# A change to a kernel

A Trainium2 kernel in raw Bass. Each change is traced through the code before it is run; then its result is given, and at the end why.

## The inputs

From the reference program:

~~~python
D_MODEL = 1024
BATCH = 1
SEQ = 512
DEPTH = 2
NORM_EPS = 1e-6
PLE_DIM = 256
D_FF = 2816
FFN_HALF = 0.5
BRANCH_WIDTH = D_MODEL // 2
N_BRANCHES = 3
MASK_VALUE = -1e30
ATTN_HEAD_DIM = 64
ATTN_HEADS = BRANCH_WIDTH // ATTN_HEAD_DIM
ATTN_KV_HEADS = ATTN_HEADS // 4
ATTN_GROUP = ATTN_HEADS // ATTN_KV_HEADS
WINDOW = 128
ATTN_BLOCK = 128
ATTN_SCALE = ATTN_HEAD_DIM ** -0.5
ATTN_IN = (ATTN_HEADS + 2 * ATTN_KV_HEADS) * ATTN_HEAD_DIM
RWKV_HEAD_DIM = 64
RWKV_HEADS = BRANCH_WIDTH // RWKV_HEAD_DIM
RWKV_W_RANK = 64
RWKV_A_RANK = 64
RWKV_G_RANK = 128
RWKV_GN_EPS = 64e-5
RWKV_DECAY_SCALE = math.exp(-0.5)
RWKV_WIDTHS = (BRANCH_WIDTH, BRANCH_WIDTH, BRANCH_WIDTH, RWKV_W_RANK, RWKV_A_RANK, RWKV_G_RANK)
RWKV_OFFSETS = tuple(int(o) for o in np.cumsum(RWKV_WIDTHS)[:-1])
RWKV_IN = sum(RWKV_WIDTHS)
HGRN_KEY_DIM = 128
HGRN_HEADS = BRANCH_WIDTH // HGRN_KEY_DIM
HGRN_VAL_DIM = BRANCH_WIDTH // HGRN_HEADS
HGRN_CHUNK = 64
HGRN_IN = 4 * BRANCH_WIDTH
~~~

The reference program's inputs, by name, type and shape:

~~~text
x: float32 [1, 512, 1024]
p: float32 [2, 1, 512, 256]
ffn1_norm: float32 [2, 1024]
ffn1_w_gate: float32 [2, 1024, 2816]
ffn1_w_up: float32 [2, 1024, 2816]
ffn1_w_down: float32 [2, 2816, 1024]
mix_norm: float32 [2, 1024]
w_in: float32 [2, 1024, 7680]
attn_sinks: float32 [2, 8]
rwkv_mu: float32 [2, 1792]
rwkv_w0: float32 [2, 512]
rwkv_w_up: float32 [2, 64, 512]
rwkv_a0: float32 [2, 512]
rwkv_a_up: float32 [2, 64, 512]
rwkv_g_up: float32 [2, 128, 512]
rwkv_k_k: float32 [2, 512]
rwkv_k_a: float32 [2, 512]
rwkv_r_k: float32 [2, 8, 64]
rwkv_ln_w: float32 [2, 512]
rwkv_ln_b: float32 [2, 512]
hgrn_lb: float32 [2, 512]
hgrn_norm: float32 [2, 128]
w_branch: float32 [2, 3, 512, 1024]
w_o: float32 [2, 1024, 1024]
ffn2_norm: float32 [2, 1024]
ffn2_w_gate: float32 [2, 1024, 2816]
ffn2_w_up: float32 [2, 1024, 2816]
ffn2_w_down: float32 [2, 2816, 1024]
ple_norm: float32 [2, 1024]
ple_w_gate: float32 [2, 1024, 1024]
ple_w_proj: float32 [2, 256, 1024]
final_norm: float32 [1024]
~~~

## The kernel

This version passes the check below. Parts that the changes do not touch are left out, as marked.

~~~python
from contextlib import ExitStack
import numpy as np
import concourse.bass as bass
from concourse import mybir
F32 = mybir.dt.float32
F32R = mybir.dt.float32r
I32 = mybir.dt.int32
ALU = mybir.AluOpType
ACT = mybir.ActivationFunctionType
AX = mybir.AxisListType
P = 128
SEQ = 512
# ... lines 13 to 16 left out
KD = D // P
# ... lines 18 to 20 left out
HD = 64
C = SEQ // HD
PAIRS = 4
# ... lines 24 to 30 left out
Z_Q, Z_K, Z_V = 0, 4, 5
Z_R, Z_RK, Z_RV, Z_WA, Z_G = 6, 10, 14, 18, 19
Z_HQ, Z_HF, Z_HI, Z_HO = 20, 24, 28, 32
Z_GATE, Z_TILES = 36, 60
Y_A, Y_B, Y_C = 0, 4, 8
W_BUF = KD * P
class Signal:
    def __init__(self, sem, ahead=1):
        self.sem, self.ahead = sem, ahead
    def at(self, n):
        return n + self.ahead
class Turns:
# ... lines 43 to 47 left out
    def nth(self, layer, section, lap, k=1):
        return layer * self.total + lap * self.per[section] + (self.base[section] + k)
SECTIONS = [("f1a_up", HALF_TILES[0], 1, (1, 1)), ("f1a_down", 4, 2, (1, 1)), ("f1b_up", HALF_TILES[1], 1, (1, 1)), ("f1b_down", 4, 2, (1, 1)),
            ("in_ab", 10, 1, (1, 1)), ("in_c", 4, 2, (1, 1, 1, 1)), ("in_gates", 4, 3, (2, 2, 1, 1)),
            ("merge", 4, 3, (1, 1, 1, 1, 1, 1)), ("w_o", 4, 1, (1, 1)),
# ... lines 53 to 77 left out
           "bonus_g"]
RW_DVE = (["dk", "k", "dr", "r", "dv", "v", "cs", "ka", "kp", "rk", "kmax", "krs", "kk", "b", "kq", "bh", "bonus", "kh",
           "NT_0", "NT_1", "X_0", "X_1", "A2T_0", "A2T_1"]
          + [f"{w}{l}_{h}" for l in _LV[:-1] for w in ("T", "XT", "X") for h in (0, 1)]
          + [f"{w}{LEVELS - 2}_{h}" for w in ("T", "XT") for h in (0, 1)]
          + ["B1T_0", "B1T_1", "B2T_0", "B2T_1", "R2", "M00", "M01", "M10", "MT"] + [f"Z{c}" for c in range(1, C)]
# ... lines 84 to 90 stand in the diff
HG_DVE = (["fl", "f", "bsum"] + [f"{x}_{j}" for j in (0, 1) for x in ("m0", "m1", "mx", "max")]
          + [f"{x}_{j}" for j in (0, 1) for x in ("den", "rec", "probs")] + ["d0", "d1"]
          + [x for l in range(LEVELS) for x in (f"d{l + 2}" if l + 2 < LEVELS else ("qb", "dend")[l + 2 - LEVELS], f"att{l}")]
          + ["S1", f"att{LEVELS}", "S2", "S3", "orec", "on", "y"])
LY_DVE = ["zero", "mt_zero", "dwa", "wa", "dg", "g", "att_zero"]
LY_ACT = ["tanh", "sigmoid", "lora_wa", "lora_g", "k00", "k01", "k10", "k11", "v"]
LY_PE = ["v"]
MASK_STEPS = 53
def step(table, n, name):
    return n * len(table) + (table.index(name) + 1)
def pe_mark(ins, signal, table, name, order):
    order.append(name)
    return ins.then_inc(signal.sem, 1)
def build_trunk(nc, d, out):
    ctx = ExitStack()
    with ctx:
        def sb(name, shape, dt=F32, scope=ctx):
            return scope.enter_context(nc.sbuf_tensor(name, shape, dt))
        def signal(name, ahead=1):
            return Signal(ctx.enter_context(nc.semaphore(name)), ahead)
# ... lines 111 to 131 left out
        before = sb("before", [P, P])
# ... lines 133 to 138 left out
        eye64 = sb("eye64", [P, HD])
        sinks = sb("sinks", [P, DEPTH * 8])
        lb = sb("lb", [P, DEPTH * PAIRS])
# ... lines 142 to 187 left out
        y_ = cs
# ... lines 189 to 195 left out
        zq = sb("zq", [P, SEQ], F32, hg)
        qs = sb("qs", [P, SEQ], F32, hg)
# ... lines 198 to 201 left out
        hz = sb("hz", [P, 4, SEQ], F32, hg)
        fg = sb("fg", [P, SEQ], F32, hg)
        logf = sb("logf", [P, SEQ], F32, hg)
# ... lines 205 to 207 left out
        hog = sb("hog", [P, SEQ], F32, hg)
# ... lines 209 to 216 left out
        ho = sb("ho", [P, SEQ], F32, hg)
# ... lines 218 to 254 left out
        yd = nc.dram_tensor("y_scratch", (12, P, SEQ), F32, kind="Internal").ap()
# ... lines 256 to 295 left out
        hz_in = dma_signal("hz_in")
        zq_in = dma_signal("zq_in")
        ya_out, yb_out, yc_out = dma_signal("ya_out"), dma_signal("yb_out"), dma_signal("yc_out")
# ... lines 299 to 309 left out
        w_dve = signal("rwkv_vector", len(RW_DVE))
        h_pe = signal("hgrn_products", len(HG_PE))
        h_act = signal("hgrn_scalar", len(HG_ACT))
        h_pool = signal("hgrn_pool", len(HG_POOL))
        h_dve = signal("hgrn_vector", len(HG_DVE))
# ... lines 315 to 330 left out
        def kview(w, k0, nk):
            return w[k0 * P:(k0 + nk) * P, :].rearrange("(k p) n -> p k n", p=P)
        block = ctx.enter_context(nc.Block())
        @block.sync
        def _(sp):
            for L in range(DEPTH):
                for name, n in ROWS:
                    src = d[name][L] if name != "rwkv_r_k" else d[name][L].rearrange("h k -> (h k)")
                    sp.dma_start(rows[COL[name]:COL[name] + n, L, :],
                                 src.rearrange("(r c) -> r c", c=P)).then_inc(rows_in, 16)
                sp.dma_start(rows[LAYER_COLS:LAYER_COLS + 8, L, :],
                             d["final_norm"].rearrange("(r c) -> r c", c=P)).then_inc(rows_in, 16)
            sp.dma_start(sinks[:], d["attn_sinks"].rearrange("l h -> (l h)").partition_broadcast(P)).then_inc(sinks_in, 16)
            sp.dma_start(xin[:], d["x"][0].rearrange("(t p) c -> p t c", p=P)).then_inc(x_in, 16)
            def load(L, section, lap, k, slot, src, n):
                use = SLOT.nth(L, section, lap, k)
                dst = wraw[:, slot, 0:n].rearrange("p (k c) -> p k c", c=P)
                before = sp.snap(w_lo[slot].at(use - 1))
                sp.wait_ge(w_lo[slot].sem, before)
                sp.dma_start(dst, src).then_inc(landed[slot], 16)
            def ffn_loads(L, f):
                tile0 = 0
                for half, tiles in zip("ab", HALF_TILES):
                    with sp.Fori(0, tiles) as j:
                        cols_j = bass.ds(sp.snap(j * P + tile0 * P), P)
# ... lines 356 to 358 left out
                    with sp.Fori(0, KD // 2) as lap:
                        for i in range(2):
                            cols_m = bass.ds(sp.snap(lap * (2 * P) + i * P), P)
                            for s in (0, 1):
                                load(L, f"f{f}{half}_down", lap, i + 1, s,
                                     kview(d[f"ffn{f}_w_down"][L], tile0 + s * nk, nk)[:, :, cols_m], nk * P)
                    tile0 += tiles
            def mixer_loads(L):
                win = kview(d["w_in"][L], 0, KD)
                def in_tile(section, lap, q, tile):
                    load(L, section, lap, q // 2 + 1, q % 2, win[:, :, bass.ds(tile * P if isinstance(tile, int) else sp.snap(tile * P), P)], W_BUF)
                for q in range(2):
                    in_tile("in_ab", 0, q, Z_WA + q)
                with sp.Fori(1, 10) as lap:
                    for q in range(2):
                        in_tile("in_ab", lap, q, lap * 2 + (q - 2))
                sp.wait_ge(used[1].sem, used[1].at(SLOT.nth(L, "f1b_down", 3, 2)))
# ... lines 376 to 391 stand in the diff
                        load(L, "w_o", lap, 1, q, kview(d["w_o"][L], 0, KD)[:, :, cols_m], W_BUF)
            with sp.Fori(0, DEPTH) as L:
                ffn_loads(L, 1)
                mixer_loads(L)
                ffn_loads(L, 2)
                sp.wait_ge(used[1].sem, used[1].at(SLOT.nth(L, "f2b_down", 3, 2)))
                sp.dma_start(praw[:], d["p"][L, 0].rearrange("(t p) c -> p t c", p=P)).then_inc(p_in, 16)
                with sp.Fori(0, KD // 2) as lap:
                    for i in range(2):
                        cols_m = bass.ds(sp.snap(lap * (2 * P) + i * P), P)
                        load(L, "ple", lap, i + 1, 0, kview(d["ple_w_gate"][L], 0, KD)[:, :, cols_m], W_BUF)
                        load(L, "ple", lap, i + 1, 1, kview(d["ple_w_proj"][L], 0, 2)[:, :, cols_m], 2 * P)
            for t in range(TT):
                sp.wait_ge(out_copied.sem, 2 * t + 2)
                sp.dma_start(out[0, t * P:(t + 1) * P, :], fout[:, t, :]).then_inc(stored, 16)
            sp.wait_ge(stored, 16 * TT)
        @block.tensor
        def _(pe):
            for s in (*used, n_sum, p_turned, w_pe, h_pe, l_pe):
                pe.sem_inc(s.sem, s.ahead)
# ... lines 412 to 427 left out
            def chunk(L, section, lap, k, slot, nk, hi, lo, k0, b, first, last, between=None, event=None,
                      span=None):
                use = SLOT.nth(L, section, lap, k)
                k_from, k_to = span or (0, nk)
                if k_from == 0:
                    pe.wait_ge(w_lo[slot].sem, w_lo[slot].at(use))
                for i in range(k_from, k_to):
# ... lines 435 to 438 left out
                    pe.matmul(bank[b][:], wh, hi[:, k0 + i, :], start=first and i == 0, stop=False)
                    pe.matmul(bank[b][:], wh, lo[:, k0 + i, :], start=False, stop=False)
                    mm = pe.matmul(bank[b][:], wl, hi[:, k0 + i, :], start=False, stop=last and i == nk - 1)
# ... lines 442 to 445 left out
            def bank_free(L, section, lap, b, k=1):
                pe.wait_ge(read[b].sem, read[b].at(BANK[b].nth(L, section, lap, k) - 1))
# ... lines 448 to 469 left out
            def in_tile(L, section, lap, q, b, k=1, between=None, event=None, span=None):
                if span is None or span[0] == 0:
                    bank_free(L, section, lap, b, k)
                chunk(L, section, lap, q // 2 + 1, q % 2, KD, ghi, glo, 0, b, True, True, between, event, span)
            def rwkv_lap(L, lap):
# ... lines 475 to 477 left out
                G = lambda q, k0, k1, between=None: in_tile(L, "in_c", lap, q, q, 1, between, None, (k0, k1))
                W = lambda sig, table, name: pe.wait_ge(sig.sem, sig.at(step(table, n, name)))
# ... lines 480 to 484 left out
                pe.wait_ge(l_act.sem, l_act.at(step(LY_ACT, L, "lora_g")))
                pe.wait_ge(w_pool.sem, w_pool.at(step(RW_POOL, n - 1, "lora_g")))
                pe.wait_ge(w_dve.sem, w_dve.at(step(RW_DVE, n - 1, "yc")))
                pe.wait_ge(w_act.sem, w_act.at(step(RW_ACT, n - 1, "y_sd")))
# ... lines 489 to 567 left out
                W(w_dve, RW_DVE, "B1T_1")
                W(w_dve, RW_DVE, "B2T_0")
                for h in range(2):
                    for t in range(TT):
                        mm = pe.matmul(bank[6][h * HD:(h + 1) * HD, t * P:(t + 1) * P], PG[:, h, t, 0:HD], NT[:, h, t, :],
                                       start=True, stop=True)
                done(mm, "R2")
                for par in range(2):
                    b = bank[7] if par == 0 else bank[4]
                    tok = slice(par * 64, par * 64 + 64)
                    for h in range(2):
                        hc = slice(h * HD, (h + 1) * HD)
                        for t in range(TT):
                            pe.matmul(b[hc, t * HD:(t + 1) * HD], PG[tok, h, t, 0:HD], b_tok[tok, t, hc], start=True, stop=True)
                            o = b[hc, (TT + t) * HD:(TT + t + 1) * HD]
                            pe.matmul(o, k_tok[tok, t, hc], v_tok[tok, t, hc], start=True, stop=False)
                            mm = pe.matmul(o, b_tok[tok, t, hc], PG[tok, h, t, HD:P], start=False, stop=True)
                    done(mm, f"state_{par}")
                W(w_dve, RW_DVE, "B2T_1")
                W(w_dve, RW_DVE, "MT")
                def state_step(i):
                    c = i + 1
                    if c <= C - 2:
                        W(w_dve, RW_DVE, f"Z{c}")
                        done(pe.matmul(bank[5][:, c * HD:(c + 1) * HD], MT[:, c, :], Z[:, c, :], start=True, stop=True), f"Z{c + 1}")
                G(3, 1, 8, state_step)
                W(w_dve, RW_DVE, f"Z{C - 1}")
                W(w_dve, RW_DVE, "R2")
                for h, b in ((0, bank[6]), (1, bank[4])):
                    hc = slice(h * HD, (h + 1) * HD)
                    for t in range(TT):
                        o = b[hc, t * P:(t + 1) * P]
                        pe.matmul(o, v_tok[:, t, hc], X[:, h, t, :], start=True, stop=False)
                        for c in (2 * t, 2 * t + 1):
                            if c:
                                pe.matmul(b[hc, c * HD:(c + 1) * HD], Z[hc, c, :], r_[hc, c * HD:(c + 1) * HD],
                                          start=False, stop=False)
                        mm = pe.matmul(o, PG[:, h, t, HD:P], NT[:, h, t, :], start=False, stop=True)
                    done(mm, f"y_{h}")
                W(w_dve, RW_DVE, "y_1")
                W(w_act, RW_ACT, "y_0")
                done(pe.matmul(bank[5][:], head_ones[:], y_[:], start=True, stop=True), "mean")
                W(w_act, RW_ACT, "y_sq")
                done(pe.matmul(bank[6][:], head_ones[:], tmp[:], start=True, stop=True), "var")
                assert order == RW_PE, order
            def hgrn_lap(L, lap):
                n = pe.snap(L * PAIRS + lap)
# ... lines 615 to 623 stand in the diff
                    jr = slice(j * 64, j * 64 + 64)
                    for t in range(TT):
                        o = bank[4 + 2 * j + t // 2]
                        for half in range(2):
                            kb = max(t - 1 + half, 0)
                            c0 = (t % 2) * 2 * P + half * P
                            mm = pe.matmul(o[:, c0:c0 + P], qs[jr, t * P:(t + 1) * P], kcur[jr, kb * P:(kb + 1) * P],
# ... lines 631 to 633 left out
                G(1)
                for j in range(2):
                    W(h_dve, HG_DVE, f"probs_{j}")
# ... lines 637 to 642 left out
                G(2)
                for j in range(2):
                    W(h_act, HG_ACT, f"probT_{j}1")
# ... lines 646 to 651 left out
                for t in range(TT):
                    mm = pe.transpose(bank[5][:, t * P:(t + 1) * P], hz[:, 2, t * P:(t + 1) * P], ident[:])
                done(mm, "hv")
                for l in range(LEVELS + 1):
                    W(h_pool, HG_POOL, f"qk{min(l, LEVELS - 1)}")
                    if l >= 2:
                        W(h_dve, HG_DVE, f"att{l - 2}")
                    b = bank[6 + l % 2]
                    for t in range(TT):
                        c = slice(t * P, (t + 1) * P)
                        if l < LEVELS:
                            mm = pe.matmul(b[:, c], qk[:, l % 2, c], qk[:, l % 2, c], start=True, stop=True)
# ... lines 664 to 671 stand in the diff
                    mm = pe.transpose(bank[4][:, t * P:(t + 1) * P], dd[:, 1, t * P:(t + 1) * P], ident[:])
                done(mm, "hk")
                W(h_act, HG_ACT, "hk_tok")
                for t in range(TT - 1):
                    mm = pe.matmul(bank[5][:, t * P:(t + 1) * P], hk_tok[:, t, :], hv_tok[:, t, :], start=True, stop=True)
                done(mm, "dS")
                G(5)
                W(h_dve, HG_DVE, "S3")
                for t in range(TT):
                    c = slice(t * P, (t + 1) * P)
# ... lines 682 to 685 left out
                W(h_act, HG_ACT, "o_sq")
                done(pe.matmul(bank[7][:], ones[:], hsq[:], start=True, stop=True), "o_norm")
                assert order == HG_PE, order
            def mixer(L):
                in_tile(L, "in_ab", 0, 0, 0, event=4 * L + 1)
                norm(4 * L + 1)
                in_tile(L, "in_ab", 0, 1, 1)
                with pe.Fori(1, 10) as lap:
                    for q in range(2):
                        in_tile(L, "in_ab", lap, q, q)
                with pe.Fori(0, PAIRS) as lap:
                    rwkv_lap(L, lap)
                pe.wait_ge(kv_in, 32 * L + 32)
                pe.wait_ge(w_dve.sem, w_dve.at(step(RW_DVE, 4 * L + 3, "y_1")))
# ... lines 700 to 702 left out
                with pe.Fori(0, PAIRS) as lap:
                    hgrn_lap(L, lap)
                with pe.Fori(0, KD // 2) as lap:
                    for q in range(6):
                        pe.wait_ge(m_lo.sem, m_lo.at(12 * L + PAIRS * (q % 3 + 1)))
                        bank_free(L, "merge", lap, q)
                        chunk(L, "merge", lap, q // 2 + 1, q % 2, PAIRS, yhi, ylo, (q % 3) * PAIRS, q, True, True)
# ... lines 710 to 749 left out
        def _(act):
            for s in (*w_hi, g_hi, g_sq, n_rms, f_sig, f_hi, p_hi, p_sig, w_act, h_act, l_act, m_hi, m_sig, m_mhi):
                act.sem_inc(s.sem, s.ahead)
            act.wait_ge(const.sem, 3)
            for i, sem in enumerate((*stage_out, ya_out, yb_out, yc_out)):
                act.dma_start(primer[i], ident[:]).then_inc(sem, 16)
            def convert(L, section, lap, k, slot, n=W_BUF):
# ... lines 757 to 759 left out
                act.activation(whi[:, slot, 0:n], wraw[:, slot, 0:n], ACT.Copy).then_inc(w_hi[slot].sem, 1)
            def prep(e, m, i, gain, hi):
                n = 8 * e + m + 1
                act.wait_ge(g_sum.sem, g_sum.at(n - 2))
                act.activation(hi[:, m, :], x[:, m, :], ACT.Copy, scale=gain).then_inc(g_hi.sem, 1)
                act.activation(xsq[:, i, :], x[:, m, :], ACT.Square).then_inc(g_sq.sem, 1)
            def norm(e):
                act.wait_ge(n_sum.sem, n_sum.at(e + 1))
                act.wait_ge(n_rstd.sem, n_rstd.at(e))
                act.activation(rstd[:], bank[7][:], ACT.Sqrt, scale=1.0 / D, bias=eps_col[:, 0:1]).then_inc(n_rms.sem, 1)
# ... lines 770 to 772 left out
            act.activation(lb[:, PAIRS:2 * PAIRS], lb_rest[:, 0:PAIRS], ACT.Sigmoid).then_inc(lb_sig.sem, 1)
# ... lines 774 to 778 left out
            def ffn(L, f, event, next_gain):
                done = L * (2 * sum(HALF_TILES)) + (f - 1) * sum(HALF_TILES)
                for half, tiles in zip("ab", HALF_TILES):
# ... lines 782 to 784 left out
                    with act.Fori(0, tiles) as j:
# ... lines 786 to 792 left out
                        act.activation(hhi[:, j, :], h[:], ACT.Copy).then_inc(f_hi.sem, 1)
# ... lines 794 to 803 left out
            def send(L, section, lap, b, tile, k=1):
                act.wait_ge(read[b].sem, read[b].at(BANK[b].nth(L, section, lap, k)))
                tile = tile if isinstance(tile, int) else act.snap(tile)
                act.dma_start(zd[bass.ds(tile, 1), :, :].rearrange("a p c -> p (a c)"), stage[:, b, :])\
                   .then_inc(stage_out[b], 16)
            def fetch(dst, tile, sem):
                tile = tile if isinstance(tile, int) else act.snap(tile)
                act.dma_start(dst, zd[bass.ds(tile, 1), :, :].rearrange("a p c -> p (a c)")).then_inc(sem, 16)
            def ahead(L, section, lap, q, n=W_BUF):
                convert(L, section, lap, (q + 1) // 2 + 1, (q + 1) % 2, n)
            def rwkv_lap(L, lap):
# ... lines 815 to 817 left out
                W = lambda sig, table, name, back=0: act.wait_ge(sig.sem, sig.at(step(table, n - back, name)))
# ... lines 819 to 825 left out
                W(w_dve, RW_DVE, "y", 1)
                done(act.activation(g_[:], bank[6][:], ACT.Copy), "g")
                done(act.activation(lw_g[:], bank[6][:], ACT.Copy, scale=col("rwkv_ln_w")), "lw_g")
                W(w_dve, RW_DVE, "yn", 1)
                W(w_dve, RW_DVE, "k")
                done(act.activation(kk[:], k_[:], ACT.Copy, scale=col("rwkv_k_k")), "kk_raw")
                done(act.activation(tmp[:], k_[:], ACT.Square, scale=col("rwkv_k_k")), "kk_sq")
                W(w_dve, RW_DVE, "v")
                for i, z0 in enumerate((Z_R, Z_RK, Z_RV)):
                    fetch(zr[:, i, 1:SEQ + 1], lap + (z0 + 1), rkv_in)
                W(w_dve, RW_DVE, "kmax")
                done(act.activation(tmp[:], tmp[:], ACT.Sqrt), "kk_root")
                W(w_dve, RW_DVE, "cs")
                done(act.activation(dec[:], cs[:], ACT.Exp, scale=-DECAY), "dec")
                done(act.activation(inc[:], cs[:], ACT.Exp, scale=DECAY), "inc")
                ahead(L, "in_c", lap, 1)
                W(w_dve, RW_DVE, "kk")
                first = lambda t: t[:].rearrange("p (c s) -> p c s", s=HD)[:, :, 0]
                done(act.activation(first(kq), first(kk), ACT.Copy), "kq0")
                W(w_pe, RW_PE, "turn_v")
                done(act.activation(v_tok[:], bank[6][:].rearrange("p (t c) -> p t c", t=TT), ACT.Copy), "v_tok")
                ahead(L, "in_c", lap, 2)
                W(w_pe, RW_PE, "turn_kq")
                done(act.activation(rhs[:, :, :, 0, :], bank[7][:].rearrange("p (t h c) -> p t h c", t=TT, h=2),
                                    ACT.Copy, scale=-1.0), "kq_tok")
                W(w_pe, RW_PE, "turn_bh")
                done(act.activation(b_tok[:], bank[4][:].rearrange("p (t c) -> p t c", t=TT), ACT.Copy), "b_tok")
                W(w_pe, RW_PE, "turn_kh")
                done(act.activation(k_tok[:], bank[5][:].rearrange("p (t c) -> p t c", t=TT), ACT.Copy), "k_tok")
                W(w_pe, RW_PE, "A2v")
                done(act.activation(rhs[:, :, :, 1, :], bank[4][:].rearrange("p (h t c) -> p t h c", t=TT, h=2),
                                    ACT.Copy), "A2v_tok")
                send(L, "in_c", lap, 0, lap * 4 + Z_HQ)
                send(L, "in_c", lap, 1, lap * 4 + (Z_HQ + 1))
                for h in range(2):
                    W(w_pe, RW_PE, f"PG_{h}")
                    done(act.activation(PG[:, h, :, :], bank[4 + h][:].rearrange("p (t c) -> p t c", t=TT), ACT.Copy), f"PG_{h}")
                ahead(L, "in_c", lap, 3)
                for par, b in ((0, bank[7]), (1, bank[4])):
                    W(w_pe, RW_PE, f"state_{par}")
                    done(act.activation(NZ[:].rearrange("p (t a) c -> p a t c", a=2)[:, par, :, :],
                                        b[:, TT * HD:2 * TT * HD].rearrange("p (t c) -> p t c", t=TT), ACT.Copy), f"NZ_{par}")
                W(w_dve, RW_DVE, "bonus")
                done(act.activation(bonus[:], bonus[:], ACT.Identity, bias=col("rwkv_ln_b")), "bonus_b")
                send(L, "in_c", lap, 2, lap * 4 + (Z_HQ + 2))
                send(L, "in_c", lap, 3, lap * 4 + (Z_HQ + 3))
                W(w_pe, RW_PE, "y_0")
                done(act.activation(y_[0:HD, :], bank[6][0:HD, :], ACT.Copy), "y_0")
                W(w_dve, RW_DVE, "yc")
# ... lines 875 to 882 stand in the diff
                order = []
                done = lambda ins, name: pe_mark(ins, h_act, HG_ACT, name, order)
# ... lines 885 to 903 stand in the diff
                act.wait_ge(sinks_in, 16)
                for j in range(2):
                    sink = sinks[:, bass.ds(act.snap(n * 2 + j), 1)]
                    W(h_dve, HG_DVE, f"max_{j}")
                    for t in range(TT):
                        ins = act.activation(sc[:, j, t, :], sc[:, j, t, :], ACT.Exp, bias=small[:, j, 1, t:t + 1],
# ... lines 910 to 912 left out
                ahead(L, "in_gates", lap, 1)
                send(L, "in_gates", lap, 0, lap * 6 + Z_GATE)
                for j in range(2):
                    for g in range(2):
                        W(h_pe, HG_PE, f"probT_{j}{g}")
                        done(act.activation(pT_[:, j, 2 * g:2 * g + 2, :, :].rearrange("p t a c -> p (t a c)"),
                                            bank[4 + 2 * j + g][:], ACT.Copy), f"probT_{j}{g}")
                send(L, "in_gates", lap, 1, lap * 6 + (Z_GATE + 1))
                ahead(L, "in_gates", lap, 2)
                act.wait_ge(ya_out, 16 * n + 16)
                W(h_pe, HG_PE, "att")
                done(act.activation(yatt[:], bank[4][:], ACT.Copy), "yatt")
                W(h_pe, HG_PE, "hv")
                done(act.activation(hv_tok[:], tokens(bank[5][:]), ACT.Copy), "hv_tok")
# ... lines 927 to 932 stand in the diff
                    m = 1 << l
                    half = lambda t: t[:, l % 2, :].rearrange("p (b a m) -> p b a m", a=2, m=m)
                    W(h_dve, HG_DVE, f"d{l}")
                    if l >= 2:
                        W(h_pool, HG_POOL, f"qk{l - 2}")
                    act.activation(half(ex)[:, :, 0, :], half(dd)[:, :, 0, :], ACT.Exp, scale=-1.0)
                    done(act.activation(half(ex)[:, :, 1, :], half(dd)[:, :, 1, :], ACT.Exp), f"ex{l}")
                    if l in (2, 5):
                        ahead(L, "in_gates", lap, l // 3 + 3)
                W(h_dve, HG_DVE, "dend")
# ... lines 943 to 952 stand in the diff
                done(act.activation(ho[:], bank[6][:], ACT.Copy), "o")
# ... lines 954 to 961 stand in the diff
                def in_lap(lap, tile):
                    for q in range(2):
                        ahead(L, "in_ab", lap, q)
                        send(L, "in_ab", lap, q, tile + q)
                in_lap(0, Z_WA)
                act.wait_ge(l_dve.sem, l_dve.at(step(LY_DVE, L, "mt_zero")))
                for b in range(2):
                    act.wait_ge(stage_out[b], 16 * STAGE[b].nth(L, "in_ab", 0) + 16)
                fetch(zr[:, 0, 1:SEQ + 1], Z_WA, wag_in)
                fetch(zr[:, 1, 1:SEQ + 1], Z_G, wag_in)
                with act.Fori(1, 5) as lap:
                    in_lap(lap, act.snap(lap * 2 - 2))
                act.wait_ge(l_dve.sem, l_dve.at(step(LY_DVE, L, "g")))
# ... lines 975 to 981 left out
                act.activation(lwa[:], lora_wa[:, 0:P], ACT.Copy).then_inc(l_act.sem, 1)
                act.activation(lg[:], lora_g[:, 0:P], ACT.Copy).then_inc(l_act.sem, 1)
                act.wait_ge(l_dve.sem, l_dve.at(step(LY_DVE, L, "g")))
                for i, z0 in enumerate((Z_R, Z_RK, Z_RV)):
                    fetch(zr[:, i, 1:SEQ + 1], z0, rkv_in)
                with act.Fori(0, PAIRS) as lap:
                    rwkv_lap(L, lap)
                act.wait_ge(rkv_in, 48 * (5 * L) + 5 * 48)
                act.wait_ge(yb_out, 16 * (4 * L) + (64 + 16))
                for b in range(4):
# ... lines 992 to 997 stand in the diff
                        act.activation(krep[r * 64:r * 64 + 64, kv, :], kvraw[kv * 64:kv * 64 + 64, 0, :], ACT.Copy)\
                           .then_inc(l_act.sem, 1)
                act.wait_ge(l_pe.sem, l_pe.at(step(LY_PE, L, "v")))
                act.activation(vtok2[:].rearrange("p k t c -> p t k c"), bank[4][:].rearrange("p (t k c) -> p t k c", t=TT, k=2),
# ... lines 1002 to 1007 stand in the diff
                    act.wait_ge(sem, 16 * (4 * L) + (64 + 16))
                gate_view = zd[Z_GATE:Z_TILES, :, :].rearrange("(b m) p c -> m p b c", b=3)
                def gate_fetch(m, i):
                    src = gate_view[bass.ds(act.snap(m), 1), :, :, :] if not isinstance(m, int) else gate_view[m:m + 1, :, :, :]
                    act.dma_start(gates[:, i, :, :], src.rearrange("a p b c -> p (a b) c")).then_inc(gates_in[i], 16)
                gate_fetch(0, 0)
                gate_fetch(1, 1)
                with act.Fori(0, 12 // Y_RAW) as lap:
                    for i in range(Y_RAW):
                        act.wait_ge(m_lo.sem, m_lo.at(12 * L + Y_RAW * lap + (i + 1 - Y_RAW)))
                        tile = act.snap(lap * Y_RAW + i)
                        act.dma_start(yraw[:, i, :], yd[bass.ds(tile, 1), :, :].rearrange("a p c -> p (a c)")).then_inc(y_in[i], 16)
                    for i in range(Y_RAW):
                        act.wait_ge(y_in[i], 16 * (12 // Y_RAW * L + lap) + 16)
                        act.activation(yhi[:, bass.ds(act.snap(lap * Y_RAW + i), 1), :].rearrange("p a c -> p (a c)"), yraw[:, i, :],
                                       ACT.Copy).then_inc(m_hi.sem, 1)
# ... lines 1024 to 1027 left out
                def merge_lap(lap, last):
                    for i in range(2):
                        u = 8 * L + 2 * lap + i + 1
                        ahead(L, "merge", lap, 3 * i, PAIRS * P)
                        ahead(L, "merge", lap, 3 * i + 1, PAIRS * P)
                        if not (last and i):
                            gate_sigmoid(4 * L + lap + (i + 1), 1 - i)
                        ahead(L, "merge", lap, 3 * i + 2, W_BUF if i else PAIRS * P)
                        act.wait_ge(m_sum.sem, m_sum.at(u))
                        act.activation(mhi[:, bass.ds(act.snap(lap * 2 + i), 1), :].rearrange("p a c -> p (a c)") if not last
                                       else mhi[:, lap * 2 + i, :], acc[:, 0, :], ACT.Copy).then_inc(m_mhi.sem, 1)
# ... lines 1039 to 1043 left out
                with act.Fori(0, KD // 2) as lap:
                    for q in range(2):
                        ahead(L, "w_o", lap, q)
                        act.wait_ge(read[q].sem, read[q].at(BANK[q].nth(L, "w_o", lap)))
                        m = act.snap(lap * 2 + q)
                        prep(4 * L + 2, m, q, lc[:, bass.ds(act.snap(m + COL["ffn2_norm"]), 1)], ghi)
            with act.Fori(0, DEPTH) as L:
# ... lines 1051 to 1055 left out
                for m in range(2):
                    act.wait_ge(p_copied.sem, p_copied.at(2 * L + m + 1))
                    act.activation(phi[:, m, :], pT[:, m, :], ACT.Copy).then_inc(p_hi.sem, 1)
# ... lines 1059 to 1076 left out
        def _(pool):
            for s in (g_sum, f_act, f_lo, p_lo, w_pool, h_pool, m_mlo):
                pool.sem_inc(s.sem, s.ahead)
# ... lines 1080 to 1178 left out
            def rwkv_lap(L, lap):
# ... lines 1180 to 1182 left out
                W = lambda sig, table, name, back=0: pool.wait_ge(sig.sem, sig.at(step(table, n - back, name)))
# ... lines 1184 to 1210 left out
            def hgrn_lap(L, lap):
# ... lines 1212 to 1214 left out
                W = lambda sig, table, name, back=0: pool.wait_ge(sig.sem, sig.at(step(table, n - back, name)))
                kv = pool.snap(lap // 2)
                pool.wait_ge(l_act.sem, l_act.at(step(LY_ACT, L, "v")))
# ... lines 1218 to 1226 left out
                done(pool.tensor_tensor(hog[:], hog[:], hz[:, 3, :], ALU.mult), "hog")
# ... lines 1228 to 1273 left out
        def _(dve):
            for s in (*w_lo, g_lo, m_lo, *read, n_rstd, f_h, p_copied, p_mul, p_add, w_dve, h_dve, l_dve, m_sum, acc_step):
                dve.sem_inc(s.sem, s.ahead)
# ... lines 1277 to 1288 left out
            def split(L, section, lap, k, slot, n=W_BUF):
                use = SLOT.nth(L, section, lap, k)
# ... lines 1291 to 1293 left out
            def ahead(L, section, lap, q, n=W_BUF):
                split(L, section, lap, (q + 1) // 2 + 1, (q + 1) % 2, n)
# ... lines 1296 to 1299 left out
            def take(L, e, section, lap, b, slot, k, out_ap):
                dve.wait_ge(n_rstd.sem, n_rstd.at(e + 1))
                dve.wait_ge(used[slot].sem, used[slot].at(SLOT.nth(L, section, lap, k)))
                dve.tensor_tensor(out_ap, bank[b][:], rstd[:], ALU.mult).then_inc(read[b].sem, 1)
            def ffn(L, f, event, next_gain):
                done = L * (2 * sum(HALF_TILES)) + (f - 1) * sum(HALF_TILES)
                for half, tiles in zip("ab", HALF_TILES):
# ... lines 1307 to 1321 left out
                    with dve.Fori(0, KD // 2) as lap:
                        for i in range(2):
# ... lines 1324 to 1330 left out
                            if half == "b":
                                prep(event + 1, m, lc[:, bass.ds(dve.snap(m + next_gain), 1)], ghi, glo)
                    done = done + tiles
            dve.wait_ge(cols_ready.sem, 1)
            lbc = lambda L: cols[:, L * LAYER_COLS + COL["hgrn_lb"]:L * LAYER_COLS + COL["hgrn_lb"] + PAIRS]
            dve.memset(lb[:, 0:PAIRS], 0.0).then_inc(lb_step.sem, 1)
            dve.tensor_tensor(lb_rest[:, 0:PAIRS], lbc(1), lbc(0), ALU.subtract).then_inc(lb_step.sem, 1)
            dve.wait_ge(lb_sig.sem, 1)
# ... lines 1339 to 1346 stand in the diff
            def rwkv_lap(L, lap):
                n = dve.snap(L * PAIRS + lap)
                order = []
                done = lambda ins, name: pe_mark(ins, w_dve, RW_DVE, name, order)
                W = lambda sig, table, name, back=0: dve.wait_ge(sig.sem, sig.at(step(table, n - back, name)))
                mine = lambda name: W(w_dve, RW_DVE, name)
                col = lambda name, i=0: lc[:, bass.ds(dve.snap(lap + (COL[name] + i)), 1)]
                chunks = lambda ap: ap.rearrange("p (c s) -> p c s", s=HD)
                tiles = lambda ap: ap.rearrange("p (t c) -> p t c", t=TT)
                bc = lambda m: m.unsqueeze(1).broadcast_to([P, TT, P])
                ahead(L, "in_c", lap, 0)
# ... lines 1358 to 1367 left out
                dve.wait_ge(yb_out, 16 * n + 16)
# ... lines 1369 to 1378 left out
                stage_take(L, "in_c", lap, 0, 0)
                W(w_act, RW_ACT, "kk_root")
                done(dve.reciprocal(tmp[:], tmp[:]), "krs")
                ahead(L, "in_c", lap, 1)
# ... lines 1383 to 1388 left out
                done(dve.tensor_tensor(chunks(kq[:])[:, :, 1:HD], chunks(kk[:])[:, :, 1:HD], chunks(dec[:])[:, :, 0:HD - 1],
                                       ALU.mult), "kq")
                last = chunks(dec[:])[:, :, HD - 1:HD].broadcast_to([P, C, HD])
# ... lines 1392 to 1456 left out
            def hgrn_lap(L, lap):
# ... lines 1458 to 1460 left out
                W = lambda sig, table, name, back=0: dve.wait_ge(sig.sem, sig.at(step(table, n - back, name)))
# ... lines 1462 to 1485 left out
                stage_take(L, "in_gates", lap, 1, 1)
                for j in range(2):
                    W(h_act, HG_ACT, f"esink_{j}")
# ... lines 1489 to 1494 left out
                stage_take(L, "in_gates", lap, 2, 2)
                def rel(l):
                    m = 1 << l
                    blocks = lambda ap: ap.rearrange("p (b s) -> p b s", s=2 * m)
                    if l >= 2:
                        W(h_act, HG_ACT, f"ex{l - 2}")
# ... lines 1501 to 1506 left out
                def place(l, between):
# ... lines 1508 to 1510 left out
                    dve.wait_ge(l_dve.sem, l_dve.at(step(LY_DVE, L, "att_zero")))
# ... lines 1512 to 1516 left out
                def from_state():
                    W(h_act, HG_ACT, "eb")
                    done(dve.tensor_tensor(qb[:], hq[:], logf[:], ALU.mult), "qb")
                def to_state():
                    W(h_act, HG_ACT, f"ex{LEVELS - 2}")
                    by_tile = lambda ap: ap.rearrange("p (b s) -> p b s", s=P)
                    done(dve.tensor_tensor(by_tile(dd[:, 1, :]), by_tile(bsum[:]),
                                           by_tile(bsum[:])[:, :, P - 1:P].broadcast_to([P, TT, P]), ALU.subtract), "dend")
                def first_state():
                    W(h_pe, HG_PE, "dS")
                    done(dve.tensor_copy(S[:, 1, :], bank[5][:, 0:P]), "S1")
# ... lines 1528 to 1541 stand in the diff
                mine("orec")
                done(dve.tensor_tensor(ho[:], ho[:], hsq[:], ALU.mult), "on")
                mine("on")
                done(dve.scalar_tensor_tensor(ho[:], ho[:], lc[:, COL["hgrn_norm"]:COL["hgrn_norm"] + 1], hog[:],
                                              ALU.mult, ALU.mult), "y")
                assert order == HG_DVE, order
            def mixer(L):
                norm(4 * L + 1)
                mark = lambda ins: ins.then_inc(l_dve.sem, 1)
                mine = lambda name: dve.wait_ge(l_dve.sem, l_dve.at(step(LY_DVE, L, name)))
                def in_lap(lap):
                    for q in range(2):
                        stage_take(L, "in_ab", lap, q, q)
# ... lines 1555 to 1560 left out
                for i, (dst, name) in enumerate(((xwa, "wa"), (xgs, "g"))):
# ... lines 1562 to 1570 left out
                with dve.Fori(0, PAIRS) as lap:
                    rwkv_lap(L, lap)
                dve.wait_ge(w_act.sem, w_act.at(step(RW_ACT, 4 * L + 3, "y_sd")))
                mark(dve.memset(attT[:], 0.0))
                with dve.Fori(0, PAIRS) as lap:
                    hgrn_lap(L, lap)
                with dve.Fori(0, 12 // Y_RAW) as lap:
                    for i in range(Y_RAW):
                        dve.wait_ge(m_hi.sem, m_hi.at(12 * L + Y_RAW * lap + (i + 1)))
                        tile = bass.ds(dve.snap(lap * Y_RAW + i), 1)
# ... lines 1581 to 1583 left out
                with dve.Fori(0, KD // 2) as lap:
                    for i in range(2):
                        u = 8 * L + 2 * lap + (i + 1)
                        for br in range(3):
                            q = 3 * i + br
                            ahead(L, "merge", lap, q, W_BUF if q == 5 else PAIRS * P)
                            dve.wait_ge(used[q % 2].sem, used[q % 2].at(SLOT.nth(L, "merge", lap, q // 2 + 1)))
# ... lines 1591 to 1596 left out
                            dve.wait_ge(read[q].sem, read[q].at(BANK[q].nth(L, "merge", lap)))
# ... lines 1598 to 1668 left out
~~~

## The check

Each version is built for the chip and then run in the instruction-level simulator with its race detector on. The run must end, and the outputs must be finite and agree with the reference within bounds. A version can fail by a data race, a semaphore race, a deadlock, NaN or inf, wrong values, a read of memory that it has not written, or a refusal by the build. The simulator fills memory that was never written with NaN and refuses most reads of bytes that still belong to an earlier tile.

## Change 1, to the kernel above

~~~diff
--- before.py
+++ after.py
@@ -84,7 +84,7 @@
           + ["y_1", "yc", "yrs", "yn", "yg", "y"])
 HG_PE = (["scores_00", "scores_01", "scores_10", "scores_11", "probT_00", "probT_01", "probT_10", "probT_11", "att", "hv"]
          + [f"att{l}" for l in range(LEVELS + 1)] + ["hk", "dS", "o", "o_norm"])
-HG_ACT = (["sig_f", "sig_q", "sig_o", "qs", "logf", "exp_0", "esink_0", "exp_1", "esink_1"]
+HG_ACT = (["qs", "sig_f", "sig_q", "sig_o", "logf", "exp_0", "esink_0", "exp_1", "esink_1"]
           + ["probT_00", "probT_01", "probT_10", "probT_11", "yatt", "hv_tok"]
           + [f"ex{l}" for l in range(LEVELS - 2)] + ["eb", f"ex{LEVELS - 2}", f"ex{LEVELS - 1}", "ed", "hk_tok", "o", "o_sq", "o_sd"])
 HG_POOL = ["kcur", "vcur", "key", "hq", "hog"] + [f"qk{l}" for l in range(LEVELS)] + ["kd"]
@@ -376,16 +376,39 @@
                 for dst, src in ((lora_wa[0:64, :], d["rwkv_w_up"]), (lora_wa[64:P, :], d["rwkv_a_up"]), (lora_g[:], d["rwkv_g_up"])):
                     sp.dma_start(dst[:, 0:WIDTH], src[L]).then_inc(lora_in, 16)
                     sp.dma_start(dst[:, WIDTH:WIDTH + P], src[L][:, 0:P]).then_inc(lora_in, 16)
-                with sp.Fori(0, PAIRS) as lap:
-                    for q in range(4):
+                def in_c(lap, qs_):
+                    for q in qs_:
                         in_tile("in_c", lap, q, lap * 4 + (Z_HQ + q))
-                with sp.Fori(0, PAIRS) as lap:
-                    for q in range(6):
+                def in_gates(lap, qs_):
+                    for q in qs_:
                         in_tile("in_gates", lap, q, lap * 6 + (Z_GATE + q))
-                with sp.Fori(0, KD // 2) as lap:
-                    for q in range(6):
-                        cols_m = bass.ds(sp.snap(lap * (2 * P) + (q // 3) * P), P)
+                def merge(lap, qs_):
+                    for q in qs_:
+                        first = (q // 3) * P
+                        cols_m = slice(first, first + P) if isinstance(lap, int) else bass.ds(sp.snap(lap * (2 * P) + first), P)
                         load(L, "merge", lap, q // 2 + 1, q % 2, kview(d["w_branch"][L, q % 3], 0, PAIRS)[:, :, cols_m], PAIRS * P)
+                def store_y(tile, lap, src, sig, table, sem):
+                    sp.wait_ge(sig.sem, sig.at(step(table, sp.snap(L * PAIRS + lap), "y")))
+                    tile = tile + lap if isinstance(lap, int) else sp.snap(lap + tile)
+                    sp.dma_start(yd[bass.ds(tile, 1), :, :].rearrange("a p c -> p (a c)"), src).then_inc(sem, 16)
+                in_c(0, (0, 1))
+                with sp.Fori(0, PAIRS - 1) as lap:
+                    in_c(lap, (2, 3))
+                    in_c(sp.snap(lap + 1), (0, 1))
+                    store_y(Y_B, lap, y_[:], w_dve, RW_DVE, yb_out)
+                in_c(PAIRS - 1, (2, 3))
+                in_gates(0, (0, 1))
+                store_y(Y_B, PAIRS - 1, y_[:], w_dve, RW_DVE, yb_out)
+                with sp.Fori(0, PAIRS - 1) as lap:
+                    in_gates(lap, (2, 3, 4, 5))
+                    in_gates(sp.snap(lap + 1), (0, 1))
+                    store_y(Y_C, lap, ho[:], h_dve, HG_DVE, yc_out)
+                in_gates(PAIRS - 1, (2, 3, 4, 5))
+                merge(0, (0, 1))
+                store_y(Y_C, PAIRS - 1, ho[:], h_dve, HG_DVE, yc_out)
+                merge(0, (2, 3, 4, 5))
+                with sp.Fori(1, KD // 2) as lap:
+                    merge(lap, range(6))
                 with sp.Fori(0, KD // 2) as lap:
                     for q in range(2):
                         cols_m = bass.ds(sp.snap(lap * (2 * P) + q * P), P)
@@ -615,9 +638,9 @@
                 order = []
                 done = lambda ins, name: pe_mark(ins, h_pe, HG_PE, name, order)
                 W = lambda sig, table, name: pe.wait_ge(sig.sem, sig.at(step(table, n, name)))
-                G = lambda q: in_tile(L, "in_gates", lap, q, q % 4, q // 4 + 1)
+                G = lambda q, k0=0, k1=KD: in_tile(L, "in_gates", lap, q, q % 4, q // 4 + 1, span=(k0, k1))
+                G(0)
                 pe.wait_ge(h_act.sem, h_act.at(step(HG_ACT, n - 1, "o_sd")))
-                G(0)
                 W(h_act, HG_ACT, "qs")
                 W(h_pool, HG_POOL, "vcur")
                 for j in range(2):
@@ -664,8 +687,7 @@
                         else:
                             mm = pe.matmul(b[:, c], key[:, c], hq[:, c], start=True, stop=True)
                     done(mm, f"att{l}")
-                    if l in (2, 5):
-                        G(l // 3 + 3)
+                    G(3 + l // 4, l % 4 * 2, l % 4 * 2 + 2)
                 W(h_pool, HG_POOL, "kd")
                 W(h_act, HG_ACT, "yatt")
                 for t in range(TT):
@@ -875,8 +897,6 @@
                 done(act.activation(tmp[:], y_[:], ACT.Square), "y_sq")
                 W(w_pe, RW_PE, "var")
                 done(act.activation(tmp[:], bank[6][:], ACT.Sqrt, scale=1.0 / HD, bias=gn_eps[:, 0:1]), "y_sd")
-                W(w_dve, RW_DVE, "y")
-                act.dma_start(yd[bass.ds(act.snap(lap + Y_B), 1), :, :].rearrange("a p c -> p (a c)"), y_[:]).then_inc(yb_out, 16)
                 assert order == RW_ACT, order
             def hgrn_lap(L, lap):
                 n = act.snap(L * PAIRS + lap)
@@ -885,19 +905,15 @@
                 W = lambda sig, table, name, back=0: act.wait_ge(sig.sem, sig.at(step(table, n - back, name)))
                 tokens = lambda ap: ap.rearrange("p (t c) -> p t c", t=TT)
                 W(h_pe, HG_PE, "hv", 1)
-                W(h_pool, HG_POOL, "hog", 1)
-                for i, z0 in enumerate((Z_HQ, Z_HF, Z_HI, Z_HO)):
-                    fetch(hz[:, i, :], lap + z0, hz_in)
-                fetch(zq[:], lap + Z_Q, zq_in)
-                act.wait_ge(hz_in, 64 * n + 64)
+                act.wait_ge(zq_in, 16 * (n + L) + 16)
+                done(act.activation(qs[:], zq[:], ACT.Copy, scale=HD ** -0.5), "qs")
+                act.wait_ge(hz_in, 64 * (n + L) + 64)
                 done(act.activation(fg[:], hz[:, 1, :], ACT.Sigmoid), "sig_f")
                 W(h_pe, HG_PE, f"att{LEVELS}", 1)
                 W(h_pool, HG_POOL, "kd", 1)
                 done(act.activation(hq[:], hz[:, 0, :], ACT.Sigmoid), "sig_q")
                 W(h_dve, HG_DVE, "y", 1)
                 done(act.activation(hog[:], hz[:, 3, :], ACT.Sigmoid), "sig_o")
-                act.wait_ge(zq_in, 16 * n + 16)
-                done(act.activation(qs[:], zq[:], ACT.Copy, scale=HD ** -0.5), "qs")
                 ahead(L, "in_gates", lap, 0)
                 W(h_dve, HG_DVE, "f")
                 done(act.activation(logf[:], fg[:], ACT.Ln), "logf")
@@ -927,6 +943,11 @@
                 act.wait_ge(h_act.sem, h_act.at(step(HG_ACT, n, "yatt")))
                 act.dma_start(yd[bass.ds(act.snap(lap + Y_A), 1), :, :].rearrange("a p c -> p (a c)"), yatt[:]).then_inc(ya_out, 16)
                 send(L, "in_gates", lap, 2, lap * 6 + (Z_GATE + 2))
+                W(h_act, HG_ACT, "sig_o")
+                W(h_pool, HG_POOL, "hog")
+                for i, z0 in enumerate((Z_HQ, Z_HF, Z_HI, Z_HO)):
+                    fetch(hz[:, i, :], lap + (z0 + 1), hz_in)
+                fetch(zq[:], lap + (Z_Q + 1), zq_in)
                 for l in range(LEVELS):
                     if l == LEVELS - 2:
                         done(act.activation(logf[:], bsum[:], ACT.Exp), "eb")
@@ -943,10 +964,10 @@
                 W(h_pool, HG_POOL, f"qk{LEVELS - 1}")
                 done(act.activation(ex[:, 1, :], dd[:, 1, :], ACT.Exp, scale=-1.0), "ed")
                 send(L, "in_gates", lap, 3, lap * 6 + (Z_GATE + 3))
-                send(L, "in_gates", lap, 0, lap * 6 + (Z_GATE + 4), 2)
                 W(h_pe, HG_PE, "hk")
                 done(act.activation(hk_tok[:], tokens(bank[4][:]), ACT.Copy), "hk_tok")
                 ahead(L, "in_gates", lap, 5)
+                send(L, "in_gates", lap, 0, lap * 6 + (Z_GATE + 4), 2)
                 send(L, "in_gates", lap, 1, lap * 6 + (Z_GATE + 5), 2)
                 W(h_pe, HG_PE, "o")
                 act.wait_ge(yc_out, 16 * n + 16)
@@ -954,8 +975,6 @@
                 done(act.activation(hsq[:], bank[6][:], ACT.Square), "o_sq")
                 W(h_pe, HG_PE, "o_norm")
                 done(act.activation(hsq[:], bank[7][:], ACT.Sqrt, scale=1.0 / P, bias=eps_col[:, 0:1]), "o_sd")
-                W(h_dve, HG_DVE, "y")
-                act.dma_start(yd[bass.ds(act.snap(lap + Y_C), 1), :, :].rearrange("a p c -> p (a c)"), ho[:]).then_inc(yc_out, 16)
                 assert order == HG_ACT, order
             def mixer(L):
                 norm(4 * L + 1)
@@ -992,6 +1011,9 @@
                     act.wait_ge(stage_out[b], 16 * STAGE[b].nth(L, "in_c", 3) + 16)
                 fetch(kvraw[:, 0, :], Z_K, kv_in)
                 fetch(kvraw[:, 1, :], Z_V, kv_in)
+                fetch(zq[:], Z_Q, zq_in)
+                for i, z0 in enumerate((Z_HQ, Z_HF, Z_HI, Z_HO)):
+                    fetch(hz[:, i, :], z0, hz_in)
                 act.wait_ge(kv_in, 32 * L + 32)
                 for kv in range(2):
                     for r in range(2):
@@ -1002,6 +1024,8 @@
                                ACT.Copy).then_inc(l_act.sem, 1)
                 with act.Fori(0, PAIRS) as lap:
                     hgrn_lap(L, lap)
+                act.wait_ge(hz_in, 64 * (5 * L) + 5 * 64)
+                act.wait_ge(zq_in, 16 * (5 * L) + 5 * 16)
                 for b in range(4):
                     act.wait_ge(stage_out[b], 16 * STAGE[b].nth(L, "in_gates", 3, 2 if b < 2 else 1) + 16)
                 for sem in (ya_out, yb_out, yc_out):
@@ -1339,8 +1363,8 @@
             dve.tensor_scalar(lb[:, PAIRS:2 * PAIRS], lb[:, PAIRS:2 * PAIRS], 1.0 - 1e-6, None, ALU.min).then_inc(lb_step.sem, 1)
             dve.wait_ge(lb_step.sem, 3)
             dve.tensor_scalar(lb_rest[:], lb[:], -1.0, 1.0, ALU.mult, ALU.add).then_inc(lb_ready.sem, 1)
-            def stage_take(L, section, lap, q, b, k=1):
-                if section != "in_c":
+            def stage_take(L, section, lap, q, b, k=1, split_before=False):
+                if section != "in_c" and not split_before:
                     ahead(L, section, lap, q)
                 dve.wait_ge(stage_out[b], 16 * STAGE[b].nth(L, section, lap, k))
                 take(L, 4 * L + 1, section, lap, b, q % 2, q // 2 + 1, stage[:, b, :])
@@ -1528,14 +1552,17 @@
                 rel(0)
                 rel(1)
                 for l in range(LEVELS):
-                    if l in (3, 6):
-                        stage_take(L, "in_gates", lap, l // 3 + 2, (l // 3 + 2) % 4, (l // 3 + 2) // 4 + 1)
+                    if l == 4:
+                        stage_take(L, "in_gates", lap, 3, 3)
+                    if l == 6:
+                        ahead(L, "in_gates", lap, 4)
                     place(l, (lambda: rel(l + 2)) if l < LEVELS - 2 else from_state if l == LEVELS - 2 else to_state)
                 place(LEVELS, first_state)
                 for t in (2, 3):
                     mine(f"S{t - 1}")
                     done(dve.scalar_tensor_tensor(S[:, t, :], S[:, t - 1, :], logf[:, t * P - 1:t * P], bank[5][:, (t - 1) * P:t * P],
                                                   ALU.mult, ALU.add), f"S{t}")
+                stage_take(L, "in_gates", lap, 4, 0, 2, split_before=True)
                 stage_take(L, "in_gates", lap, 5, 1, 2)
                 W(h_act, HG_ACT, "o_sd")
                 done(dve.reciprocal(hsq[:], hsq[:]), "orec")
~~~

### Trace

1. The diff in order.
- `HG_ACT`: `qs` moves to the front.
- SP: the in_c, in_gates and merge loads are regrouped, and `store_y` takes over the Y_B and Y_C stores (`yb_out`, `yc_out`, `yd`).
- PE `hgrn_lap`: `G` gains a span, `G(0)` moves above the `o_sd` wait, and tiles 3 and 4 go out in pieces inside the level loop.
- ACT `rwkv_lap`: the wait on `y` and the store go.
- ACT `hgrn_lap`: the fetches of `hz` and `zq` move one lap ahead, `qs` goes first, send 4 moves below `hk_tok`, and the Y_C store goes.
- ACT `mixer`: fetches for lap 0, and closing waits on `hz_in` and `zq_in`.
- DVE: `stage_take` gets `split_before`; take 3 is at l == 4, the split of tile 5 at l == 6, take 4 after S3.

2. Table order. ACT marks `qs`, `sig_f`, `sig_q`, `sig_o`, then `logf`, which matches the new list, so the assert holds. What did a wait on `qs` imply before? It covered the three sigmoids and the `hz_in` wait. PE's later `hv` transposes of `hz[:, 2]` follow `probT_{j}1`, which ACT marks after its `hz_in` wait. The last level reads `hq` and `key` after Pool's `qk6`, which is after `hq` in `HG_POOL`. The printed PE reads stay covered. Pool's own waits are left out.

3. Fetch counts. A layer issues one group before the laps and one in each of 4 laps: 5 groups, 320 on `hz_in` and 80 on `zq_in`. Lap wait: 64*(n+L)+64 = 64*(5L+lap)+64. L=0 lap 0: 64; lap 3: 256; end: 320. L=1 lap 0: 384, the sixth group. `zq_in`: 16, 64, 80, then 96. Each wait needs every increment issued so far, so no later DMA can fill it.

4. Fetch indices. On lap 3 the tiles are `lap + (z0 + 1)`: 24, 28, 32, 36 and 4, all below 60. Tile 36 is `Z_GATE`; is its read unordered with its write? It is sent on lap 0 from `stage[:, 0]`. DVE's take 4 of that lap waits for `stage_out[0]` before incrementing `read[0]`, and ACT waits for `read[0]` in its next send. The write precedes the lap 3 fetch. Layer 1 rewrites it after ACT's wait for 320. Closed.

5. Overwriting `hz` and `zq`. Readers of `hz` in a lap are the three sigmoids, Pool's `hq` and `hog`, and PE's `hv`. The fetch follows `W(h_pe, HG_PE, "hv")`, `W(h_act, HG_ACT, "sig_o")` and `W(h_pool, HG_POOL, "hog")`. `qs`, the reader of `zq`, stands before `sig_o` in the table. Could the wait on `hog` block? Pool's `hog` needs `sig_o`, already issued. Closed.

6. The fetches before lap 0 write scope `hg`, whose bytes may have been RWKV's. ACT has waited for `yb_out` at 16*(4L)+80, the primer plus every Y_B store, each of which follows DVE's `y`. It has also waited for `rkv_in` at five groups. PE's `mean` and `var` products precede `y`. At the other end both new waits precede `gate_fetch`, so the unused fetch of lap 3 has landed before merge buffers are written.

7. Early `qs` write. `W(h_pe, HG_PE, "hv", 1)` still stands first, and the scores that read `qs` come before `hv`. `fg` keeps that wait; the removed wait on the previous `hog` is met inside the preceding lap. `hog` is written by `sig_o` after `W(h_dve, HG_DVE, "y", 1)`. ACT writes `ho` after `yc_out` ≥ 16n+16.

8. Removed wait on `y` in ACT's RWKV lap. The printed `g_` copy has `W(w_dve, RW_DVE, "y", 1)`. Lines 819 to 825 stand before it and are left out; nothing is claimed for them. `y_` is `cs`; DVE waits for `yb_out` at 16n+16 near the start of a lap, which is the primer plus n stores.

9. Two queues now increment `yb_out`. Could store 0 meet the primer's wait? DVE waits for 16 before producing `y` of n=0, and SP stores after that `y`. For `yc_out`, ACT waits for 16n+16 before `o`, which precedes `y`. Each increment is ordered after the preceding wait. No semaphore race.

10. SP order, RWKV. `in_c(0,(0,1))`; trip 0 loads (0,2), (0,3), (1,0), (1,1), then store 0. Load (1,0) needs the split of (0,2), and (1,1) that of (0,3); the DVE calls `ahead` 1 and 2 make them within lap 0. `ahead(3)` splits (1,0), already loaded before SP waits for `y`. On lap 3 the next tiles are in_gates (0,0) and (0,1), loaded before store 3. The sequence of slot uses is unchanged. No cycle.

11. SP order, HGRN. Before store lap, (lap+1,0) needs the split of (lap,4), made at l == 4, and (lap+1,1) that of (lap,5), made at l == 6. Both precede `y`. `ahead(5)` splits (lap+1,0), loaded by then. After lap 3, merge (0,0) and (0,1) play that part. `merge(0, ...)` takes a plain slice `first:first+P`, 0:128 or 128:256, matching the register form at lap 0. Laps 1 to 3 follow, 24 loads in all.

12. PE pieces. Is the span complete? The loop runs `range(LEVELS + 1)`. The value of `LEVELS` is left out, but the old code used l = 6 inside `range(LEVELS)`, and levels with m = 1<<l over tiles of 128 end at m = 64, giving 7. So l = 0..3 give tile 3 pieces 0-2, 2-4, 4-6, 6-8, and l = 4..7 give the same for tile 4. `start` is true at i == 0 alone. Level products between pieces write banks 6 and 7, the accumulations banks 3 and 0. The Trainium skill's PSUM page says `first_mm` clears bits of its own 2 KiB bank only, so the open sums survive.

13. Cycle at tile 4? PE at l = 4 needs both weight halves. ACT converts tile 4 at its l = 2. DVE splits it at l == 4, after `place(3)`, which needs PE's `att3`, already issued. Take 3 needs `used` for tile 3, finished by PE at l = 3. ACT's convert of tile 5 at l = 5 needs tile 3 used: yes. DVE's split at l == 6 needs that convert: yes. PE reaches l = 7 with `att5` and `qk6` available.

14. Tail. PE finishes tile 4, then `hk`. ACT: send 3 (take 3 done), `hk_tok`, `ahead(5)` (slot 0 free as tile 4 is used, next tile loaded). PE: `dS`. DVE: S1, S2, S3, take 4, then take 5 whose split needs ACT's `ahead(5)`, placed before send 4. ACT's send 4 needs take 4, which needs `dS`, which needs `hk_tok`, issued earlier. Had send 4 stayed above `hk_tok` it would have closed a cycle; it was moved. PE's `G(5)` has its split from l == 6, and `o` follows S3.

15. `G(0)` ahead of `o_sd`: it writes bank 0, freed by take 4, with the weights split by take 5's `ahead`. Scores in banks 4 to 7 still follow `o_sd` of n-1, and DVE's reads of banks 5 to 7 end with S3, for which PE waited. Closed.

16. Weighing. No printed access or wait fails. The riskiest new access is the one-lap-ahead fetch into `hz`, closed by the waits on `hv`, `sig_o` and `hog` and by the final count of 320. The residual risk lies in left-out ACT lines 819 to 825 and Pool waits. The forecast is a pass.

Verdict before the run: it passes the check (chance of passing: 86 in 100).

### Result

The version passed the check.

## Why change 1 passed

A near version deadlocked:

~~~text
DeadlockException: Deadlock detected!
simulate(): machine quiescent with 13 timeline(s) still parked — deadlock:
  Core 0: SP waits for DVE, DVE waits for ACT, ACT waits for SP.
  The program has branches, so an instruction said to be still to come may never run.
  Core 0: SP is stuck at I-7726 (FusedRegOps, just before kernel.py:383): rwkv_vector (Sem172) is 130 and must be >= 148. DVE I-6325 (TensorTensor, kernel.py:1368) adds 1 on each pass of its loop, and DVE is stuck in that loop at I-6594; 73 more instructions would add to it.
[cut]
~~~

From that version to this one:

~~~diff
--- before.py
+++ after.py
@@ -377,18 +377,37 @@
                     sp.dma_start(dst[:, 0:WIDTH], src[L]).then_inc(lora_in, 16)
                     sp.dma_start(dst[:, WIDTH:WIDTH + P], src[L][:, 0:P]).then_inc(lora_in, 16)
-                with sp.Fori(0, PAIRS) as lap:
-                    for q in range(4):
+                def in_c(lap, qs_):
+                    for q in qs_:
                         in_tile("in_c", lap, q, lap * 4 + (Z_HQ + q))
-                    sp.wait_ge(w_dve.sem, w_dve.at(step(RW_DVE, sp.snap(L * PAIRS + lap), "y")))
-                    sp.dma_start(yd[bass.ds(sp.snap(lap + Y_B), 1), :, :].rearrange("a p c -> p (a c)"), y_[:]).then_inc(yb_out, 16)
-                with sp.Fori(0, PAIRS) as lap:
-                    for q in range(6):
+                def in_gates(lap, qs_):
+                    for q in qs_:
                         in_tile("in_gates", lap, q, lap * 6 + (Z_GATE + q))
-                    sp.wait_ge(h_dve.sem, h_dve.at(step(HG_DVE, sp.snap(L * PAIRS + lap), "y")))
-                    sp.dma_start(yd[bass.ds(sp.snap(lap + Y_C), 1), :, :].rearrange("a p c -> p (a c)"), ho[:]).then_inc(yc_out, 16)
-                with sp.Fori(0, KD // 2) as lap:
-                    for q in range(6):
-                        cols_m = bass.ds(sp.snap(lap * (2 * P) + (q // 3) * P), P)
+                def merge(lap, qs_):
+                    for q in qs_:
+                        first = (q // 3) * P
+                        cols_m = slice(first, first + P) if isinstance(lap, int) else bass.ds(sp.snap(lap * (2 * P) + first), P)
                         load(L, "merge", lap, q // 2 + 1, q % 2, kview(d["w_branch"][L, q % 3], 0, PAIRS)[:, :, cols_m], PAIRS * P)
+                def store_y(tile, lap, src, sig, table, sem):
+                    sp.wait_ge(sig.sem, sig.at(step(table, sp.snap(L * PAIRS + lap), "y")))
+                    tile = tile + lap if isinstance(lap, int) else sp.snap(lap + tile)
+                    sp.dma_start(yd[bass.ds(tile, 1), :, :].rearrange("a p c -> p (a c)"), src).then_inc(sem, 16)
+                in_c(0, (0, 1))
+                with sp.Fori(0, PAIRS - 1) as lap:
+                    in_c(lap, (2, 3))
+                    in_c(sp.snap(lap + 1), (0, 1))
+                    store_y(Y_B, lap, y_[:], w_dve, RW_DVE, yb_out)
+                in_c(PAIRS - 1, (2, 3))
+                in_gates(0, (0, 1))
+                store_y(Y_B, PAIRS - 1, y_[:], w_dve, RW_DVE, yb_out)
+                with sp.Fori(0, PAIRS - 1) as lap:
+                    in_gates(lap, (2, 3, 4, 5))
+                    in_gates(sp.snap(lap + 1), (0, 1))
+                    store_y(Y_C, lap, ho[:], h_dve, HG_DVE, yc_out)
+                in_gates(PAIRS - 1, (2, 3, 4, 5))
+                merge(0, (0, 1))
+                store_y(Y_C, PAIRS - 1, ho[:], h_dve, HG_DVE, yc_out)
+                merge(0, (2, 3, 4, 5))
+                with sp.Fori(1, KD // 2) as lap:
+                    merge(lap, range(6))
                 with sp.Fori(0, KD // 2) as lap:
                     for q in range(2):
@@ -946,8 +965,8 @@
                 done(act.activation(ex[:, 1, :], dd[:, 1, :], ACT.Exp, scale=-1.0), "ed")
                 send(L, "in_gates", lap, 3, lap * 6 + (Z_GATE + 3))
-                send(L, "in_gates", lap, 0, lap * 6 + (Z_GATE + 4), 2)
                 W(h_pe, HG_PE, "hk")
                 done(act.activation(hk_tok[:], tokens(bank[4][:]), ACT.Copy), "hk_tok")
                 ahead(L, "in_gates", lap, 5)
+                send(L, "in_gates", lap, 0, lap * 6 + (Z_GATE + 4), 2)
                 send(L, "in_gates", lap, 1, lap * 6 + (Z_GATE + 5), 2)
                 W(h_pe, HG_PE, "o")
~~~

The easiest place to break is the new store on SP's queue. `store_y` waits for DVE's `y`, while ACT and DVE need the next lap's first weight tile before `y` can come: ACT's `ahead(L, "in_c", lap, 3)` converts tile 0 of lap + 1.

The near version loaded only the four tiles of its own lap and then waited. The message fits lap 0. `y` is last in `RW_DVE`, the semaphore starts at the table's length, and 148 = 2 × 74; at 130, 56 marks had come. SP waits for DVE, DVE for ACT, ACT for SP. ACT's place is likely that `ahead`, whose tile SP had not loaded.

Here `in_c(sp.snap(lap + 1), (0, 1))` stands before `store_y(Y_B, ...)`. `in_gates(0, (0, 1))`, its form for lap + 1 and `merge(0, (0, 1))` do the same at the later seams.

The second hunk removes another cycle, which the near run did not reach (not run). Send 4 needs take 4, which stands after `S3`; the state copies need `dS`, and `dS` needs `hk_tok`. Send 4 therefore has to follow `hk_tok` on ACT.

The rule comes from the code and the message: a wait blocks everything behind it on its queue, so nothing behind it may be needed for the awaited count.

The trace in hindsight. Steps 10 and 11 decided it: they show each next pair of loads standing before the store's wait, with the splits those loads need made before `y`. Step 14 closes the second cycle, the one around send 4. The counts hold: 64 to 256 and then 320 on `hz_in`, 384 at layer 1 lap 0, 80 and 96 on `zq_in`, 24 merge loads.

Step 16 ranked the early `hz` fetch as riskiest, while the near run broke at the order of SP's loads. Step 10 rested on DVE calls `ahead` 2 and 3 in lines left out, step 12 on a value of `LEVELS` inferred as 7, and steps 5 and 8 partly on unprinted Pool and ACT lines. The pass settles these for the simulator; it settles nothing about the chip.

To carry over. When a store that waits for a lap's result moves onto the queue that also loads weights, list every load the other engines need before that result, the next lap's prefetch included, and check that each is issued ahead of the wait, at section seams as well.
